# A change to a kernel

A Trainium2 kernel in raw Bass. Each change is traced through the code before it is run; then its result is given, and at the end why.

## The inputs

From the reference program:

~~~python
D_MODEL = 1024
BATCH = 1
SEQ = 256
DEPTH = 2
HEAD_DIM = 64
N_MIXERS = 4
GROUP_HEADS = D_MODEL // HEAD_DIM // N_MIXERS
GROUP_WIDTH = GROUP_HEADS * HEAD_DIM
MIX_WIDTH = N_MIXERS * GROUP_WIDTH
MLA_Q_RANK = 256
MLA_KV_RANK = 128
MLA_NOPE = 64
MLA_ROPE = 32
MLA_V = HEAD_DIM
DIL_CONFIGS = ((128, 1), (512, 4), (2048, 16))
DIFF_QK = HEAD_DIM // 2
DIFF_V = HEAD_DIM
D_FF_DENSE = 2816
N_EXPERTS = 8
TOP_K = 2
D_FF_EXPERT = 3584
N_DENSE = (DEPTH + 1) // 2
N_MOE = DEPTH // 2
ROPE_THETA = 10000.0
NORM_EPS = 1e-6
BLOCK = 128
NEG_INF = -1e30
IN_SIZES = (MLA_Q_RANK, MLA_KV_RANK, MLA_ROPE,
            GROUP_WIDTH, GROUP_WIDTH, GROUP_WIDTH,
            GROUP_WIDTH, GROUP_WIDTH, GROUP_WIDTH, GROUP_HEADS,
            GROUP_WIDTH, GROUP_WIDTH, GROUP_WIDTH)
IN_WIDTH = 2724
kernel_name = 'hybrid_parallel_group_decoder'
_drawn_inputs = setup_inputs
def setup_inputs(seed: int = 0) -> dict:
    key = jax.random.key(seed)
    ks = jax.random.split(key, 24)
    gain = lambda k, shape: 1.0 + _normal(k, shape, 0.01)
    return {
        'x': _normal(ks[0], (BATCH, SEQ, D_MODEL), 1.0),
        'g_mix': gain(ks[1], (DEPTH, D_MODEL)),
        'w_in': _normal(ks[2], (DEPTH, D_MODEL, IN_WIDTH), D_MODEL ** -0.5),
        'b_forget': _normal(ks[3], (DEPTH, GROUP_HEADS), 0.1),
        'g_q_lat': gain(ks[4], (DEPTH, MLA_Q_RANK)),
        'g_kv_lat': gain(ks[5], (DEPTH, MLA_KV_RANK)),
        'w_uq': _normal(ks[6], (DEPTH, MLA_Q_RANK, GROUP_HEADS * (MLA_NOPE + MLA_ROPE)), MLA_Q_RANK ** -0.5),
        'w_ukv': _normal(ks[7], (DEPTH, MLA_KV_RANK, GROUP_HEADS * (MLA_NOPE + MLA_V)), MLA_KV_RANK ** -0.5),
        'lambda_q1': _normal(ks[8], (DEPTH, DIFF_QK), 0.1),
        'lambda_k1': _normal(ks[9], (DEPTH, DIFF_QK), 0.1),
        'lambda_q2': _normal(ks[10], (DEPTH, DIFF_QK), 0.1),
        'lambda_k2': _normal(ks[11], (DEPTH, DIFF_QK), 0.1),
        'g_diff_sub': gain(ks[12], (DEPTH, DIFF_V)),
        'w_out': _normal(ks[13], (DEPTH, MIX_WIDTH, D_MODEL), MIX_WIDTH ** -0.5),
        'g_ffn': gain(ks[14], (DEPTH, D_MODEL)),
        'w_ffn_gate': _normal(ks[15], (N_DENSE, D_MODEL, D_FF_DENSE), D_MODEL ** -0.5),
        'w_ffn_up': _normal(ks[16], (N_DENSE, D_MODEL, D_FF_DENSE), D_MODEL ** -0.5),
        'w_ffn_down': _normal(ks[17], (N_DENSE, D_FF_DENSE, D_MODEL), D_FF_DENSE ** -0.5),
        'w_router': _normal(ks[18], (N_MOE, D_MODEL, N_EXPERTS), D_MODEL ** -0.5),
        'w_exp_gate': _normal(ks[19], (N_MOE, N_EXPERTS, D_MODEL, D_FF_EXPERT), D_MODEL ** -0.5),
        'w_exp_up': _normal(ks[20], (N_MOE, N_EXPERTS, D_MODEL, D_FF_EXPERT), D_MODEL ** -0.5),
        'w_exp_down': _normal(ks[21], (N_MOE, N_EXPERTS, D_FF_EXPERT, D_MODEL), D_FF_EXPERT ** -0.5),
        'g_final': gain(ks[22], (D_MODEL,)),
    }
def setup_inputs(seed=0):
    import zlib
    import numpy as np
    out = dict(_drawn_inputs(seed))
    spreads = {}
    factors = {'g_mix': 3.965,
     'g_q_lat': 8.0,
     'g_kv_lat': 8.0,
     'g_diff_sub': 16.034,
     'g_final': 31.929,
     'g_ffn': 5.279}
    for name, (base, spread) in spreads.items():
        noise = np.random.default_rng([zlib.crc32(name.encode()), seed]).standard_normal(out[name].shape)
        drawn = base * np.exp(spread * noise) if base else spread * noise
        out[name] = jnp.asarray(drawn.astype(out[name].dtype))
    for name, factor in factors.items():
        out[name] = (out[name] * factor).astype(out[name].dtype)
    return out
~~~

## The kernel

This version passes the check below. Parts that the changes do not touch are left out, as marked.

~~~python
import math
from contextlib import ExitStack
import concourse.bass as bass
import numpy as np
from concourse import mybir
F32 = mybir.dt.float32
F32R = mybir.dt.float32r
I32 = mybir.dt.int32
U32 = mybir.dt.uint32
ALU = mybir.AluOpType
ACT = mybir.ActivationFunctionType
AX = mybir.AxisListType
P = 128
D_MODEL, SEQ, DEPTH = 1024, 256, 2
TILES = SEQ // P
KC = D_MODEL // P
HEADS, HEAD_DIM = 4, 64
# ... lines 18 to 22 left out
D_FF, D_FF_EXPERT, EXPERTS = 2816, 3584, 8
# ... lines 24 to 32 left out
NZ = len(Z_COLS)
RING = 7
SLOT = 4096
FW = 512
FF_STEPS = -(-D_FF // FW)
EX_STEPS = D_FF_EXPERT // FW
EX_CHUNKS = 3 * EX_STEPS
# ... lines 40 to 100 left out
def _constants():
    p = np.arange(P)[:, None]
    d1 = P + p - np.arange(SEQ)[None, :]
    count = sum(((d1 >= 0) & (d1 % dil == 0) & (d1 <= win)).astype(int) for win, dil in DIL_CONFIGS)
    parts = [
# ... lines 106 to 114 left out
        ("empty", np.stack([0 * p, SEQ + p, 0 * p], axis=2).repeat(EXPERTS, axis=1).reshape(P, 3 * EXPERTS)),
    ]
    for half in (16, 32):
        inv = np.float32(10000.0) ** (-np.arange(half, dtype=np.float32) / np.float32(half))
        for t in range(TILES):
            ang = (np.arange(P, dtype=np.float32)[:, None] + P * t) * inv[None, :].astype(np.float32)
            parts += [(f"cos{half}_{t}", np.cos(ang)), (f"sin{half}_{t}", np.sin(ang)),
                      (f"nsin{half}_{t}", -np.sin(ang))]
    at = 0
    for name, a in parts:
        CONST[name] = (at, a.shape[1])
        at += a.shape[1]
    return np.ascontiguousarray(np.concatenate([a for _, a in parts], axis=1).astype(np.float32))
CONSTANTS = _constants()
ALL = slice(None)
def plan_chunks(w):
# ... lines 131 to 133 left out
    for l in range(DEPTH):
        for c in range(NZ):
# ... lines 136 to 139 left out
            if c == 2:
                chunks.append([(0, (KC, b - a + HEADS), slice(0, b - a), rows(w["w_in"][l][:, a:b])),
                               (0, (KC, b - a + HEADS), slice(b - a, None),
                                rows(w["w_in"][l][:, FCOL:FCOL + HEADS]))])
            else:
                chunks.append([(0, (KC, b - a), ALL, rows(w["w_in"][l][:, a:b]))])
        for h in range(2):
            chunks.append([(0, (KC, FW), ALL, rows(w["w_out"][l][:, h * FW:(h + 1) * FW]))])
        if l == 0:
            for kind, s in ff_order(FF_STEPS):
                a, b = s * FW, min((s + 1) * FW, D_FF)
                if kind == "d":
                    chunks.append([(0, ((b - a) // P, D_MODEL), ALL, rows(w["w_ffn_down"][0][a:b, :]))])
                else:
                    src = w["w_ffn_gate"] if kind == "g" else w["w_ffn_up"]
                    chunks.append([(0, (KC, b - a), ALL, rows(src[0][:, a:b]))])
    return chunks
def tasks(steps):
    order = ff_order(steps)
    out = {}
    for j in range(steps):
        at = order.index(("u", j))
        for what, n in (("silu", at), ("act", at + 1), ("parts", at + 2)):
            out.setdefault(min(n, len(order) - 1), []).append((what, j))
    return out
def ff_order(steps):
    out = []
    for s in range(steps):
        out += [("g", s), ("u", s)]
        if s:
            out.append(("d", s - 1))
    return out + [("d", steps - 1)]
UNITS = 4
EX_UNITS = 4 * EX_CHUNKS
assert EX_UNITS % UNITS == 0
# ... lines 175 to 179 left out
FF_AT = L_CHUNKS
L1_AT = L_CHUNKS + 3 * FF_STEPS
# ... lines 182 to 185 left out
EX_POS = {c: i for i, c in enumerate(ff_order(EX_STEPS))}
FF_POS = {c: FF_AT + i for i, c in enumerate(ff_order(FF_STEPS))}
HT_BASE = {0: 0, 2: 4, 3: 8}
def tile_half(n, b):
    return divmod(b, 2) if n % 2 else (b % 2, b // 2)
MIXER_CHUNKS = ["Z0", "Z1", "LM", "Z2", "Z3", "Z4", "Z5", "W0", "W1"]
def mixer_chunk(l, name):
# ... lines 193 to 201 stand in the diff
M1_SLOTS = (1, 2, 3, 0)
def slot_plan():
    ff = [FF_SLOTS[k % RING] for k in range(2 * RING)] + [4, 5, 6, 4]
    assert len(ff) == L1_AT - FF_AT
    return [m % RING_A for m in range(L_CHUNKS)] + ff + [M1_SLOTS[m % RING_A] for m in range(L_CHUNKS)]
SLOT_OF = slot_plan()
def chunk_slot(n):
    return SLOT_OF[n] if n < EX_AT else EX_SLOTS[(n - EX_AT) % RING]
def units_through(n):
    if FF_AT <= n < L1_AT:
        kind, s = ff_order(FF_STEPS)[n - FF_AT]
        return FF_UNIT[(kind, s)] + ff_quarters(s)
# ... lines 214 to 217 left out
def build(nc, w, out):
# ... lines 219 to 232 left out
    with ExitStack() as ctx:
        def sb(name, shape, dt=F32):
            return ctx.enter_context(nc.sbuf_tensor(name, shape, dt))
        def sem(name):
            return ctx.enter_context(nc.semaphore(name))
        ps = ctx.enter_context(nc.psum_tensor("ps", [P, 8, 512], F32))
# ... lines 239 to 242 left out
        split = sb("split", [P, UNITS, 2, 1024], F32R)
        hTs = sb("hTs", [P, 2, KC, SEQ], F32R)
        x = sb("x", [P, TILES, D_MODEL])
        hn = sb("hn", [P, TILES, D_MODEL])
        y = hn
        hT = sb("hT", [P, KC, SEQ])
        yTs = hTs
# ... lines 250 to 258 left out
        w_r = sb("w_r", [P, KC, EXPERTS])
# ... lines 260 to 288 left out
        wideT = mx("wideT", [P, 2, HEADS, SEQ])
        pairT = mx("pairT", [P, 2, 2, SEQ])
        E = mx("E", [P, 2, 1024])
        pT = mx("pT", [P, 2, 8, P])
        qA = z[:, :, 0:HEADS * QK_A]
        latn = E[:, :, :].rearrange("p a b -> p (a b)")[:, 0:TILES * 384].rearrange("p (t n) -> p t n", t=TILES)
        latT = pT[:, :, :, :].rearrange("p a b c -> p (a b c)")[:, 0:3 * SEQ].rearrange("p (c n) -> p c n", c=3)
        mixer_mem.close()
# ... lines 297 to 302 stand in the diff
        slots = sb("slots", [P, 2, TILES, EXPERTS])
        slot_f = sb("slot_f", [P, 2, TILES])
        slot_i = sb("slot_i", [P, 2, TILES], U32)
        facts = sb("facts", [P, 2, TILES, 3], U32)
        sel = sb("sel", [P, TILES, SLOTS])
        back_id = sb("back_id", [P, 1 + TILES])
        xgTs = [hTs[:, :, :, :].rearrange("p i c n -> p (i c n)")[:, b * 2 * KC * SLOTS:(b + 1) * 2 * KC * SLOTS].rearrange(
            "p (i c n) -> p i c n", i=2, c=KC) for b in range(2)]
        ex_actTs = [acts[:, :, b * FW:(b + 1) * FW].rearrange("p i (q n) -> p i q n", q=4) for b in range(2)]
        ex_act = [ff_act[:, b * FW:(b + 1) * FW] for b in range(2)]
        xg = hn[:, 0, :]
        ex_out = hn[:, 1, :]
        hn_d = nc.dram_tensor("hn_rows", (SEQ, D_MODEL), F32).ap()
        xy_d = nc.dram_tensor("xy_rows", (SEQ + P, D_MODEL), F32).ap()
# ... lines 317 to 370 left out
        hi_done = sem("hi_done")
        lo_done = sem("lo_done")
        unit_done = sem("unit_done")
        hTh_done = sem("hTh_done")
        hTl_done = sem("hTl_done")
        ff_sd = sem("ff_silu")
        ff_ad = sem("ff_act")
# ... lines 378 to 383 stand in the diff
        empty_done, empty_out = sem("empty_done"), sem("empty_out")
        hn_out, xy_out, xy_again = sem("hn_out"), sem("xy_out"), sem("xy_again")
        sel_done = sem("sel_done")
        slots_done = sem("slots_done")
        slots_out = sem("slots_out")
        meta_in = sem("meta_in")
        xg_in = sem("xg_in")
# ... lines 391 to 406 left out
        def gains(n):
            a = GAIN_AT["g_ffn" if n % 2 else "g_mix"] + (n // 2) * KC
            return g_cols[:, a:a + KC]
# ... lines 410 to 414 left out
        def mixer_part(l, j):
# ... lines 416 to 422 left out
            return n, ks, wid, slot_view(n, 0, (KC, wid))[:, ks[0]:ks[0] + 2, :]
# ... lines 424 to 430 left out
        def ex_unit(u, cols=1024):
            return split[:, u % UNITS, 0, 0:cols], split[:, u % UNITS, 1, 0:cols]
        def as_block(ap, n):
            return ap.rearrange("p (a b) -> p a b", a=n)
        def ff_parts(kind, s):
            n, nq = FF_POS[(kind, s)], ff_quarters(s)
            if kind == "d":
                w_c = slot_view(n, 0, (nq, D_MODEL))
                return [(FF_UNIT[(kind, s)] + q, w_c[:, q:q + 1, :]) for q in range(nq)]
            w_c = slot_view(n, 0, (KC, nq * P))
            return [(FF_UNIT[(kind, s)] + q, w_c[:, :, q * P:(q + 1) * P]) for q in range(nq)]
# ... lines 442 to 453 left out
        def _(sp):
# ... lines 455 to 475 left out
            for name in ("g_mix", "g_ffn"):
                a = GAIN_AT[name]
                first.append((g_rows[a:a + DEPTH * KC, :], w[name].rearrange("l (c p) -> (l c) p", p=P)))
# ... lines 479 to 485 left out
            for dst, src in first:
                sp.dma_start(dst, src).then_inc(first_in, 16)
# ... lines 488 to 499 left out
            for dst, src in small:
                sp.dma_start(dst, src).then_inc(small_in, 16)
# ... lines 502 to 507 left out
            def expert_chunk(i, e, c):
# ... lines 509 to 512 left out
                kind, s = ff_order(EX_STEPS)[c % EX_CHUNKS]
                if kind == "d":
                    dst = slot_view(n, 0, (4, D_MODEL))
                    src = down_w[:, bass.ds(e * FQ + 4 * s, 4), :]
                else:
                    dst = slot_view(n, 0, (KC, FW))
                    src = (gate_w if kind == "g" else up_w)[:, bass.ds(e * KC, KC), s * FW:(s + 1) * FW]
                sp.dma_start(dst, src).then_inc(slot_in[chunk_slot(n)], 16)
# ... lines 521 to 528 left out
            def store(r):
                for t in range(TILES):
                    sp.wait_ge(out_ready, r * TILES + t + 1)
                    sp.dma_start(out[0].rearrange("(t p) d -> p t d", p=P)[:, t, :], hn[:, t, :]).then_inc(stored, 16)
# ... lines 533 to 545 left out
        def _(pool):
# ... lines 547 to 551 left out
            def rsqrt_mean(dst, src, n, width, signal):
                link(pool.tensor_scalar(dst, src, 1.0 / n, EPS, ALU.mult, ALU.add))
                pool.tensor_tensor(dst, dst, half_neg[:, 0:width], ALU.pow).then_inc(signal, 1)
# ... lines 555 to 558 left out
            def rope_b_tile(l, t):
# ... lines 560 to 567 left out
                pool.tensor_tensor(v, a, b, ALU.add).then_inc(rope_b[l], 1)
            def mixer(l):
# ... lines 570 to 583 left out
                for t in range(TILES):
                    pool.wait_ge(z_done[l], 2 * 4 + t + 1)
                    q = z[:, t, QCOL:QCOL + GROUP].rearrange("p (h d) -> p h d", h=HEADS)
                    pool.tensor_scalar(qC[:, t, :, 0:HEAD_DIM], q, HEAD_DIM ** -0.5, None,
                                       ALU.mult).then_inc(augq_done[l], 1)
            def token_rows():
                for t in range(TILES):
                    pool.wait_ge(hn_done, TILES + t + 1)
                    pool.dma_start(hn_d[t * P:(t + 1) * P, :], hn[:, t, :]).then_inc(hn_out, 16)
# ... lines 593 to 610 left out
            def scatter(i):
                r, e = divmod(i, EXPERTS)
                pool.wait_ge(eo_done, 2 * (i + 1))
                pool.indirect_dma_start(xy_d, bass.IndirectOffsetOnAxis(ap=meta[:, r, e, 1:2], axis=0),
                                        ex_out, None, compute_op=ALU.add).then_inc(scattered, 16)
# ... lines 616 to 661 left out
        def _(act):
# ... lines 663 to 667 left out
            def squares(n, t):
                act.activation(hn[:, t, :], x[:, t, :], ACT.Square, accum_out=sumsq[:, n, t:t + 1]).then_inc(sq_done, 1)
            def norm(n):
# ... lines 671 to 675 left out
                if n == 1:
                    for b in range(4):
                        act.wait_ge(hT_ps, 4 * n + b + 1)
                        high(n, b, ps[:, 2 + b % 2, :].rearrange("p (c n) -> p c n", c=4))
                    dense_chunk("g", 0, 2, 4)
                else:
                    act.dma_start(xy_d[SEQ:SEQ + P, :], x[:, 0, :]).then_inc(xy_out, 16)
                    expert_chunk(0, 0, 2, 4)
            def mixer_high(l, j):
# ... lines 685 to 690 left out
                if v >= UNITS:
                    act.wait_ge(unit_done, v + 1 - UNITS)
                act.activation(as_block(ex_unit(v, 2 * wid)[0], 2), src, ACT.Copy).then_inc(hi_done, 1)
            def mixer(l):
                def z_chunk(c, t):
# ... lines 696 to 698 left out
                    else:
                        act.wait_ge(unit_done, mixer_unit(l, 4 * c + 3) + 1)
# ... lines 701 to 703 left out
                    if c == 2:
                        act.activation(z[:, t, FCOL:FCOL + HEADS], ps[:, t, b - a:b - a + HEADS], ACT.Copy, scale=rms)
                    if c == NZ - 1:
                        act.activation(kC[:, t, :, 0:HEAD_DIM], as_block(ps[:, t, 0:GROUP], HEADS), ACT.Copy,
# ... lines 708 to 710 left out
                    act.activation(z[:, t, a:b], ps[:, t, a - first:b - first], ACT.Copy,
# ... lines 712 to 720 left out
                def pt_copy(k, b):
                    act.wait_ge(pt_ps[l], pt_done(k) - pt_batches(k) + b + 1)
                    act.activation(pT[:, k % 2, 4 * b:4 * b + 4, :],
                                   ps[:, 7, :].rearrange("p (b n) -> p b n", b=4),
                                   ACT.Copy).then_inc(pt_ev[l], 1)
                def y_high(n):
# ... lines 727 to 732 left out
                    if step == "YB":
                        act.activation(yTs[:, 0, 2:4, :], bank.rearrange("p (c n) -> p c n", c=2),
                                       ACT.Copy).then_inc(yh_done[l], 1)
                    elif step == "Y0":
                        act.activation(yTs[:, 0, 6:8, tok], src[:, 0:2], ACT.Copy, scale=g_sub[:, l:l + 1])
                        act.activation(yTs[:, 0, 0:2, tok], src[:, 2:4], ACT.Copy).then_inc(yh_done[l], 1)
                    else:
                        act.activation(yTs[:, 0, 4:6, tok], src, ACT.Copy).then_inc(yh_done[l], 1)
                def latent_products(step, t):
                    if step == "LMq":
                        act.wait_ge(lm_ps[l], 2 * t + 1)
                        act.activation(qA[:, t, :], ps[:, LM_BANK[t], 0:HEADS * QK_A], ACT.Copy).then_inc(uq_done[l], 1)
                    else:
                        act.wait_ge(lm_ps[l], 2 * t + 2)
                        kv = ps[:, LM_BANK[t] + 1, :].rearrange("p (h d) -> p h d", h=HEADS)
                        act.activation(kA[:, t, :, 0:NOPE], kv[:, :, 0:NOPE], ACT.Copy)
                        act.activation(vA[:, t, :].rearrange("p (h d) -> p h d", h=HEADS),
                                       kv[:, :, NOPE:], ACT.Copy).then_inc(ukv_done[l], 1)
# ... lines 751 to 781 left out
                    elif step == "N":
                        expert_chunk(0, 0, at[0], at[0] + 1)
            def dense_chunk(kind, s, first=0, last=4):
                n = FF_POS[(kind, s)]
                if first == 0:
                    act.wait_ge(slot_in[chunk_slot(n)], landed[n])
                for v, src in ff_parts(kind, s)[first:last]:
                    if v >= UNITS:
# ... lines 790 to 795 stand in the diff
                                i * EX_LAND + (landed_ex[c % EX_CHUNKS] + (c // EX_CHUNKS) * EX_LAND))
                for u in range(first, last):
                    v = EX_BASE + 4 * c + u
                    act.wait_ge(unit_done, i * EX_UNITS + (v + 1 - UNITS))
                    act.activation(ex_unit(v)[0], ex_part(c, u), ACT.Copy).then_inc(hi_done, 1)
            def high(n, b, src):
                t, half = tile_half(n, b)
                act.activation(hTs[:, 0, 4 * half:4 * half + 4, t * P:(t + 1) * P], src, ACT.Copy).then_inc(hTh_done, 1)
            def high_hT(n, b):
                t, half = tile_half(n, b)
                act.wait_ge(hT_done, HT_BASE[n] + b + 1)
                high(n, b, hT[:, 4 * half:4 * half + 4, t * P:(t + 1) * P])
            def dense_ff():
                after = tasks(FF_STEPS)
                for n, (kind, s) in enumerate(ff_order(FF_STEPS)):
                    if n:
                        dense_chunk(kind, s)
# ... lines 813 to 828 stand in the diff
                if n >= 2:
                    act.wait_ge(actT_ps, n - 1)
                act.activation(ex_act[n % 2], ps[:, 0, :], ACT.Silu).then_inc(silu_done, 1)
            def act_high(n):
                act.wait_ge(actT_ps, n + 1)
                act.activation(ex_actTs[n % 2][:, 0], ps[:, 4 + n % 2, :].rearrange("p (q n) -> p q n", q=4),
                               ACT.Copy).then_inc(acth_done, 1)
            def token_high(i):
                act.wait_ge(xg_ps, i + 1)
                act.activation(xgTs[i % 2][:, 0], xg_bank(), ACT.Copy).then_inc(xgh_done, 1)
            def put_out(i, h):
                if h == 0:
                    act.wait_ge(unit_done, (i + 1) * EX_UNITS + EX_BASE)
# ... lines 842 to 846 left out
                act.activation(ex_out[:, xcols(h)], ps[:, 2 + h, :], ACT.Copy, scale=gate_of(i)).then_inc(eo_done, 1)
            def expert_items(first):
                after = tasks(EX_STEPS)
                last = first + EXPERTS - 1
                for i in range(first, last + 1):
                    for c in range(1, EX_CHUNKS):
# ... lines 853 to 862 left out
                        for what, j in after.get(c, ()):
                            if what == "silu":
                                silu(i * EX_STEPS + j)
                            elif what == "parts" and j < EX_STEPS - 1:
# ... lines 867 to 893 left out
            count = act.value_load(most_i[0:1, 0:1], min_val=0, max_val=SEQ)
# ... lines 895 to 901 left out
        def _(dve):
# ... lines 903 to 907 left out
            def turned(n, b):
# ... lines 909 to 911 left out
                dve.tensor_tensor(hT[:, 4 * half:4 * half + 4, t * P:(t + 1) * P],
                                  ps[:, 2 + b % 2, :].rearrange("p (c n) -> p c n", c=4), g,
                                  ALU.mult).then_inc(hT_done, 1)
            def token_rows(n, t):
                dve.wait_ge(grow_in, 16 if n == 1 else 32)
                dve.wait_ge(rstd_done, TILES * n + t + 1)
                dve.scalar_tensor_tensor(hn[:, t, :], x[:, t, :], rstd[:, n, t:t + 1], g_row[:, :],
                                         ALU.mult, ALU.mult).then_inc(hn_done, 1)
            def norm_ff():
                token_rows(1, 0)
                token_rows(1, 1)
                for b in range(4):
# ... lines 924 to 926 left out
                    low(hTs[:, 1, at[0], at[1]], ps[:, 2 + b % 2, :].rearrange("p (c n) -> p c n", c=4),
                        hTs[:, 0, at[0], at[1]], hTl_done)
# ... lines 929 to 931 left out
            def mixer_low(l, j):
                v = mixer_unit(l, j)
                _, _, wid, src = mixer_part(l, j)
                high, lo = ex_unit(v, 2 * wid)
                dve.wait_ge(hi_done, v + 1)
                low(as_block(lo, 2), src, as_block(high, 2), lo_done)
# ... lines 938 to 948 left out
            def mixer(l):
# ... lines 950 to 952 left out
                def latents():
# ... lines 954 to 968 left out
                    for t in range(TILES):
                        dve.tensor_scalar(latn[:, t, 0:Q_RANK], z[:, t, CQ:CQ + Q_RANK],
                                          lat_r[:, t, 0:1], None, ALU.mult)
                        dve.tensor_scalar(latn[:, t, Q_RANK:], z[:, t, CKV:CKV + KV_RANK],
                                          lat_r[:, t, 1:2], None, ALU.mult).then_inc(lat_done[l], 1)
# ... lines 974 to 989 left out
                def mask(k):
# ... lines 991 to 995 left out
                    dve.scalar_tensor_tensor(e, s, SCALE[g], bc(m, 1, [P, n, nk]), ALU.mult,
                                             ALU.add).then_inc(mask_done[l], 1)
# ... lines 998 to 1016 left out
                def output(k):
# ... lines 1018 to 1021 left out
                    dst = y[:, t, c0:c0 + nh * HEAD_DIM]
# ... lines 1023 to 1038 left out
                def squares_d():
                    dve.wait_ge(y_done[l], D_JOBS)
                    sq = tmp_a[:, :].rearrange("p (t h d) -> p t h d", t=TILES, h=HEADS)
                    link(dve.tensor_tensor(sq, yd, yd, ALU.mult))
                    dve.tensor_reduce(d_ss[:, :], tmp_a[:, :].rearrange("p (h d) -> p h d", h=8), AX.X,
                                      ALU.add).then_inc(d_sq[l], 1)
                def norm_d():
                    dve.wait_ge(d_rs[l], 1)
                    for t in range(TILES):
                        dve.tensor_tensor(yd[:, t], yd[:, t], bc(d_r[:, 4 * t:4 * t + 4], 2, [P, HEADS, HEAD_DIM]),
                                          ALU.mult).then_inc(yd_done[l], 1)
                def y_low(n):
# ... lines 1051 to 1055 left out
                    if step == "YB":
                        low(yTs[:, 1, 2:4, :], bank.rearrange("p (c n) -> p c n", c=2), yTs[:, 0, 2:4, :], bt_done[l])
                    elif step == "Y0":
                        dve.scalar_tensor_tensor(yTs[:, 1, 6:8, tok], src[:, 0:2], g_sub[:, l:l + 1],
                                                 yTs[:, 0, 6:8, tok].bitcast(F32), ALU.mult, ALU.subtract)
                        low(yTs[:, 1, 0:2, tok], src[:, 2:4], yTs[:, 0, 0:2, tok], bt_done[l])
                    else:
                        low(yTs[:, 1, 4:6, tok], src, yTs[:, 0, 4:6, tok], bt_done[l])
                def latents_turned(t):
                    src = batch(BATCH["LT"][t])[:, 0:3 * P].rearrange("p (c n) -> p c n", c=3)
                    a = GAIN_AT["latent"] + 3 * l
                    dve.tensor_tensor(latT[:, :, t * P:(t + 1) * P], src, bc(g_cols[:, a:a + 3], 2, [P, 3, P]),
                                      ALU.mult).then_inc(bt_done[l], 1)
# ... lines 1069 to 1080 left out
                def forget_sums():
                    src = batch(BATCH["CS"][0])[:, 0:TILES * HEADS].rearrange("p (t h) -> p t h", t=TILES)
                    dve.tensor_copy(qC[:, :, :, HEAD_DIM], src)
                    dve.tensor_scalar(kC[:, :, :, HEAD_DIM + 1], src, -1.0, None, ALU.mult).then_inc(bt_done[l], 1)
                def add_out(t, h):
                    if t == 0:
                        dve.wait_ge(w_ps[l], h + 1)
                    else:
                        dve.wait_ge(unit_done, mixer_unit(l, MIX_UNITS - 2 + h) + 1)
                    ins = dve.tensor_tensor(x[:, t, xcols(h)], x[:, t, xcols(h)], ps[:, W_BANK[h][t], :], ALU.add)
# ... lines 1091 to 1148 left out
                    elif step == "X":
                        add_out(*divmod(at[0], 2))
            def low(dst, src, high, signal):
                dve.tensor_tensor(dst, src, high.bitcast(F32), ALU.subtract).then_inc(signal, 1)
            def dense_chunk(kind, s, first=0, last=4):
                for v, src in ff_parts(kind, s)[first:last]:
                    n = src.shape[1]
# ... lines 1156 to 1161 stand in the diff
                    high, lo = ex_unit(v)
                    dve.wait_ge(hi_done, i * EX_UNITS + (v + 1))
                    low(lo, ex_part(c, u), high, lo_done)
            def low_hT(n, b):
                t, half = tile_half(n, b)
                dve.wait_ge(hTh_done, 4 * n + b + 1)
                at = (slice(4 * half, 4 * half + 4), slice(t * P, (t + 1) * P))
                low(hTs[:, 1, at[0], at[1]], hT[:, at[0], at[1]], hTs[:, 0, at[0], at[1]], hTl_done)
            def dense_ff():
                dense_chunk("g", 0, 2, 4)
                after = tasks(FF_STEPS)
                for n, (kind, s) in enumerate(ff_order(FF_STEPS)):
                    if n:
                        dense_chunk(kind, s)
                    for what, j in after.get(n, ()):
# ... lines 1177 to 1189 stand in the diff
                for t in range(TILES):
                    for h in range(2):
                        if (t, h) == (TILES - 1, 1):
                            dve.wait_ge(unit_done, FF_BASE + FF_UNITS)
                        else:
                            dve.wait_ge(ff_ps, 2 * t + h + 1)
                        ins = dve.tensor_tensor(x[:, t, xcols(h)], x[:, t, xcols(h)], ps[:, 4 + 2 * t + h, :], ALU.add)
                    ins.then_inc(x_done, 1)
            def route_tile(t):
                dve.wait_ge(logit_ps, t + 1)
                dve.wait_ge(rstd_done, TILES * 3 + t + 1)
                link(dve.tensor_scalar(logits[:, t, :], ps[:, t, 0:EXPERTS], rstd[:, 3, t:t + 1], None,
                                       ALU.mult))
# ... lines 1203 to 1209 left out
                dve.tensor_tensor(chosen[:, t, :], hot[:, 0, t, :], hot[:, 1, t, :], ALU.add).then_inc(chosen_done, 1)
            def place_tile(t):
                dve.wait_ge(rank_ps, t + 1)
                link(dve.tensor_tensor(place[:, t, :], ps[:, 4 + t, 0:EXPERTS], chosen[:, t, :], ALU.mult))
                dve.tensor_scalar(sel[:, t, :], cst("iota1"), place[:, t, 0:1], None, ALU.is_equal).then_inc(sel_done, 1)
            def slot_facts():
                dve.wait_ge(route_exp, 1)
                for j in range(2):
                    ins = dve.scalar_tensor_tensor(slots[:, j], place[:, :, :], float(EXPERTS),
                                                   bc(cst("iota8_m8"), 1, [P, TILES, EXPERTS]), ALU.mult, ALU.add)
                link(ins)
                for j in range(2):
                    ins = dve.tensor_tensor(slots[:, j], slots[:, j], hot[:, j], ALU.mult)
                link(ins)
                link(dve.tensor_reduce(slot_f[:, :, :], slots[:, :, :, :], AX.X, ALU.add))
# ... lines 1225 to 1228 left out
                link(dve.tensor_scalar(route[:, 2, :], route[:, 1, :], 1.0, None, ALU.add))
                gates = facts[:, :, :, 2].bitcast(F32)
                link(dve.reciprocal(gates[:, 0, :], route[:, 2, :]))
                dve.tensor_tensor(gates[:, 1, :], route[:, 1, :], gates[:, 0, :], ALU.mult).then_inc(slots_done, 1)
# ... lines 1233 to 1246 left out
            def back_rows():
                dve.wait_ge(meta_in, 16 * ROUNDS)
                link(dve.tensor_copy(back_id[:, 0:1], meta[:, 0, LAST_ITEM, 1:2]))
                for t in range(TILES):
                    ins = dve.tensor_scalar(back_id[:, t + 1:t + 2], back_id[:, 0:1], float(1 - P * t), None, ALU.add)
# ... lines 1252 to 1255 left out
            def act_times(n):
                i, j = divmod(n, EX_STEPS)
                dve.wait_ge(silu_done, n + 1)
                dve.wait_ge(unit_done, i * EX_UNITS + EX_BASE + 4 * EX_POS[("u", j)] + 4)
                dve.tensor_tensor(ex_act[n % 2], ex_act[n % 2], ps[:, 1, :], ALU.mult).then_inc(act_done, 1)
            def act_low(n):
                dve.wait_ge(acth_done, n + 1)
                low(ex_actTs[n % 2][:, 1], ps[:, 4 + n % 2, :].rearrange("p (q n) -> p q n", q=4),
                    ex_actTs[n % 2][:, 0], actl_done)
            def token_low(i):
                dve.wait_ge(xgh_done, i + 1)
                low(xgTs[i % 2][:, 1], xg_bank(), xgTs[i % 2][:, 0], xgT_done)
            def expert_items(first):
                after = tasks(EX_STEPS)
                last = first + EXPERTS - 1
                for i in range(first, last + 1):
                    for c in range(1, EX_CHUNKS):
# ... lines 1273 to 1282 left out
                        if "parts" in now:
                            act_low(now["parts"])
# ... lines 1285 to 1290 left out
            def add_last():
                dve.wait_ge(unit_done, EXPERTS * EX_UNITS + EX_BASE)
                dve.wait_ge(scattered, 16 * LAST_ITEM)
                dve.tensor_scalar(ex_out[:, xcols(1)], ps[:, 3, :], gate_of(LAST_ITEM), None, ALU.mult).then_inc(eo_done, 1)
                for t in range(TILES):
                    dve.wait_ge(x_back[t], 16)
                    for h in range(2):
                        dve.wait_ge(back_ps, 2 * t + h + 1)
                        ins = dve.tensor_tensor(x[:, t, xcols(h)], x[:, t, xcols(h)], ps[:, 4 * t + h, :], ALU.add)
                    ins.then_inc(x_done, 1)
            def final_rows(n):
                dve.wait_ge(grow_in, 48)
                for t in range(TILES):
                    dve.wait_ge(rstd_done, TILES * n + t + 1)
                    dve.scalar_tensor_tensor(hn[:, t, :], x[:, t, :], rstd[:, n, t:t + 1], g_row[:, :],
                                             ALU.mult, ALU.mult).then_inc(out_ready, 1)
# ... lines 1307 to 1348 left out
        def _(pe):
# ... lines 1350 to 1369 left out
            def three(dst, a, b, first, last):
                for i, (ia, ib) in enumerate(((0, 0), (0, 1), (1, 0))):
                    ins = pe.matmul(dst, a[ia], b[ib], start=(first and i == 0), stop=(last and i == 2))
                return ins
            def mixer(l):
# ... lines 1375 to 1383 left out
                def z_unit(j, tiles=range(TILES)):
                    c, u = divmod(j, 4)
                    ks, wid, parts = mixer_parts(j)
# ... lines 1387 to 1389 left out
                    for t in tiles:
# ... lines 1391 to 1401 left out
                        elif t == TILES - 1:
                            ins.then_inc(unit_done, 1)
                def w_unit(j):
                    h, _ = W_UNITS[j - 4 * NZ]
                    ks, _, parts = mixer_parts(j)
# ... lines 1407 to 1415 left out
                    ins.then_inc(unit_done, 1)
                def w_end(t):
                    pe.wait_ge(bt_done[l], BATCH["YC"][t] + 1)
                    for h in range(2):
                        ks, _, parts = mixer_parts(4 * NZ + 6 + h)
                        y_times_w(h, t, ks, parts).then_inc(unit_done if t else w_ps[l], 1)
# ... lines 1422 to 1575 left out
            def dense_ff():
                pe.wait_ge(hTl_done, 8)
                def down(q, t, h, parts, first, last):
                    a = q * SEQ + t * P
                    return three(ps[:, 4 + 2 * t + h, :], [acts[:, i, a:a + P] for i in range(2)],
                                 [p[:, xcols(h)] for p in parts], first, last)
                def last_down(nq):
                    units = []
                    for q in range(nq):
                        v = FF_UNIT[("d", FF_STEPS - 1)] + q
                        pe.wait_ge(lo_done, v + 1)
                        units.append(ex_unit(v))
                    for t in range(TILES):
                        for h in range(2):
                            for q, parts in enumerate(units):
                                ins = down(q, t, h, parts, False, q == nq - 1)
                                if (t, h) == (TILES - 1, 1):
                                    ins.then_inc(unit_done, 1)
                            if (t, h) != (TILES - 1, 1):
                                ins.then_inc(ff_ps, 1)
                for kind, s in ff_order(FF_STEPS):
# ... lines 1597 to 1606 stand in the diff
                    for q in range(nq):
                        v = FF_UNIT[(kind, s)] + q
                        pe.wait_ge(lo_done, v + 1)
                        parts = ex_unit(v)
                        if kind == "d":
                            for t in range(TILES):
# ... lines 1613 to 1623 stand in the diff
                for t in range(TILES):
                    pe.wait_ge(hT_done, HT_BASE[3] + 2 * t + 2)
                    for k in range(KC):
                        ins = pe.matmul(ps[:, t, 0:EXPERTS], hT[:, k, t * P:(t + 1) * P], w_r[:, k, :],
                                        start=(k == 0), stop=(k == KC - 1))
                    ins.then_inc(logit_ps, 1)
                for t in range(TILES):
# ... lines 1631 to 1634 left out
            def first_tokens():
                pe.wait_ge(hn_done, 2 * TILES)
                pe.wait_ge(sel_done, TILES)
                for c in range(KC):
                    for t in range(TILES):
                        ins = pe.matmul(xg_bank()[:, c, :], hn[:, t, c * P:(c + 1) * P], sel[:, t, :],
# ... lines 1641 to 1644 left out
            def turn_tokens(i):
                pe.wait_ge(xg_in, i * 16)
                pe.wait_ge(xgT_done, i)
                for c in range(KC):
# ... lines 1649 to 1654 left out
            def product(i, kind, j):
                n, bank = i * EX_STEPS + j, 0 if kind == "g" else 1
                if n:
                    pe.wait_ge(silu_done if kind == "g" else act_done, n)
                for u in range(4):
                    parts = unit(i, EX_POS[(kind, j)], u)
                    for k in range(2):
                        ins = three(ps[:, bank, :], [xgTs[i % 2][:, h, 2 * u + k, :] for h in range(2)],
                                    [p[:, k * FW:(k + 1) * FW] for p in parts],
                                    u == 0 and k == 0, u == 3 and k == 1)
                    ins.then_inc(unit_done, 1)
# ... lines 1666 to 1672 left out
            def down(i, j, quarters):
# ... lines 1674 to 1679 left out
                for q in quarters:
                    parts = unit(i, EX_POS[("d", j)], q)
                    for h in range(2):
                        ins = three(ps[:, 2 + h, :], [ex_actTs[n % 2][:, p, q, :] for p in range(2)],
                                    [p[:, xcols(h)] for p in parts],
                                    j == 0 and q == 0, j == EX_STEPS - 1 and q == 3)
                    ins.then_inc(unit_done, 1)
            def expert_items(first):
                after = tasks(EX_STEPS)
                last = first + EXPERTS - 1
                for i in range(first, last + 1):
                    pe.wait_ge(xgT_done, i + 1)
                    for c, (kind, s) in enumerate(ff_order(EX_STEPS)):
                        if c == TURN_AT and i < last:
                            turn_tokens(i + 1)
                        if kind == "d" and s == EX_STEPS - 2:
# ... lines 1696 to 1698 left out
                        elif kind == "d":
                            down(i, s, range(4))
                        else:
                            product(i, kind, s)
# ... lines 1703 to 1724 left out
            count = pe.value_load(most_i[0:1, 0:1], min_val=0, max_val=SEQ)
# ... lines 1726 to 1733 left out
GAIN_AT = {"g_mix": 0, "g_ffn": DEPTH * KC, "latent": 2 * DEPTH * KC, "g_diff_sub": 2 * DEPTH * KC + 3 * DEPTH}
GAIN_ROWS = 2 * DEPTH * KC + 4 * DEPTH
# ... lines 1736 to 1750 left out
~~~

## The check

Each version is built for the chip and then run in the instruction-level simulator with its race detector on. The run must end, and the outputs must be finite and agree with the reference within bounds. A version can fail by a data race, a semaphore race, a deadlock, NaN or inf, wrong values, a read of memory that it has not written, or a refusal by the build. The simulator fills memory that was never written with NaN and refuses most reads of bytes that still belong to an earlier tile.

## Change 1, to the kernel above

~~~diff
--- before.py
+++ after.py
@@ -193,9 +193,12 @@
     return (L1_AT if l else 0) + MIXER_CHUNKS.index(name)
 def mixer_unit(l, j):
     return (M1_BASE if l else 0) + j
+def ff_sums(s, q):
+    return 4 * s + q + 1
 def ff_quarters(s):
     return min(4, (D_FF - s * FW) // P)
 FF_UNIT = {c: FF_BASE + sum(ff_quarters(s) for _, s in ff_order(FF_STEPS)[:i]) for i, c in enumerate(ff_order(FF_STEPS))}
+FF_SUM_OF = {FF_UNIT[(kind, s)] + q: (kind, s, q) for kind, s in ff_order(FF_STEPS) if kind != "d" for q in range(ff_quarters(s))}
 RING_A = 4
 FF_SLOTS = (1, 2, 4, 5, 6, 3, 0)
 EX_SLOTS = (2, 3, 4, 5, 6, 0, 1)
@@ -297,6 +300,9 @@
         ring_b = sb("ring_b", [P, RING - RING_A, SLOT])
         acts = sb("acts", [P, 2, 4 * SEQ], F32R)
         ff_act = sb("ff_act", [P, 4 * SEQ])
+        ff_gate = sb("ff_gate", [P, 4 * SEQ])
+        ff_up = hn[:, 0, :]
+        ff_acts = (ff_act, ff_gate)
         chosen = sb("chosen", [P, TILES, EXPERTS])
         place = sb("place", [P, TILES, EXPERTS])
         place_2 = sb("place_2", [P, TILES, 1])
@@ -378,6 +384,8 @@
         ff_ah = sem("ff_ah")
         ff_al = sem("ff_al")
         ff_ps = sem("ff_ps")
+        ff_gs, ff_us = sem("ff_gate_sum"), sem("ff_up_sum")
+        ff_gr, ff_ur = sem("ff_gate_rest"), sem("ff_up_rest")
         logit_ps, top_done, route_exp, chosen_done = sem("logit_ps"), sem("top_done"), sem("route_exp"), sem("chosen_done")
         rank_ps, count_ps, count_done = sem("rank_ps"), sem("count_ps"), sem("count_done")
         grow_in = sem("grow_in")
@@ -790,6 +798,16 @@
                         act.wait_ge(unit_done, v + 1 - UNITS)
                     dst = ex_unit(v, src.shape[1] * src.shape[2])[0]
                     act.activation(as_block(dst, src.shape[1]), src, ACT.Copy).then_inc(hi_done, 1)
+                    if v - UNITS in FF_SUM_OF:
+                        product_rest(*FF_SUM_OF[v - UNITS])
+            def product_rest(kind, s, q):
+                act.wait_ge(unit_done, FF_UNIT[(kind, s)] + q + 1)
+                if kind == "g" and s >= 2:
+                    act.wait_ge(ff_al, s - 1)
+                elif kind == "u" and s:
+                    act.wait_ge(ff_ad, s)
+                dst = (ff_acts[s % 2] if kind == "g" else ff_up)[:, q * SEQ:(q + 1) * SEQ]
+                act.activation(dst, ps[:, q, SEQ:2 * SEQ], ACT.Copy).then_inc(ff_gr if kind == "g" else ff_ur, 1)
             def expert_chunk(i, c, first=0, last=4):
                 if first == 0:
                     act.wait_ge(slot_in[chunk_slot(EX_AT + c)],
@@ -813,16 +831,13 @@
                     for what, j in after.get(n, ()):
                         nq = ff_quarters(j)
                         if what == "silu":
-                            act.wait_ge(unit_done, FF_UNIT[("g", j)] + nq)
-                            if j:
-                                act.wait_ge(ff_al, j)
-                            act.activation(ff_act[:, 0:nq * SEQ].rearrange("p (b n) -> p b n", n=512),
-                                           ps[:, 0:nq // 2, :], ACT.Silu).then_inc(ff_sd, 1)
+                            act.wait_ge(ff_gs, ff_sums(j, nq - 1))
+                            act.activation(ff_acts[j % 2][:, 0:nq * SEQ], ff_acts[j % 2][:, 0:nq * SEQ], ACT.Silu).then_inc(ff_sd, 1)
                         elif what == "parts":
                             act.wait_ge(ff_ad, j + 1)
                             if j:
                                 act.wait_ge(unit_done, FF_UNIT[("d", j - 1)] + ff_quarters(j - 1))
-                            act.activation(acts[:, 0, 0:nq * SEQ], ff_act[:, 0:nq * SEQ], ACT.Copy).then_inc(ff_ah, 1)
+                            act.activation(acts[:, 0, 0:nq * SEQ], ff_acts[j % 2][:, 0:nq * SEQ], ACT.Copy).then_inc(ff_ah, 1)
             def silu(n):
                 i, j = divmod(n, EX_STEPS)
                 act.wait_ge(unit_done, i * EX_UNITS + EX_BASE + 4 * EX_POS[("g", j)] + 4)
@@ -1156,6 +1171,12 @@
                     high, lo = ex_unit(v, n * src.shape[2])
                     dve.wait_ge(hi_done, v + 1)
                     low(as_block(lo, n), src, as_block(high, n), lo_done)
+                    if v - UNITS in FF_SUM_OF:
+                        product_sum(*FF_SUM_OF[v - UNITS])
+            def product_sum(kind, s, q):
+                dve.wait_ge(ff_gr if kind == "g" else ff_ur, ff_sums(s, q))
+                dst = (ff_acts[s % 2] if kind == "g" else ff_up)[:, q * SEQ:(q + 1) * SEQ]
+                dve.tensor_tensor(dst, dst, ps[:, q, 0:SEQ], ALU.add).then_inc(ff_gs if kind == "g" else ff_us, 1)
             def expert_chunk(i, c, first=0, last=4):
                 for u in range(first, last):
                     v = EX_BASE + 4 * c + u
@@ -1177,13 +1198,12 @@
                         nq = ff_quarters(j)
                         if what == "act":
                             dve.wait_ge(ff_sd, j + 1)
-                            dve.wait_ge(unit_done, FF_UNIT[("u", j)] + nq)
-                            dve.tensor_tensor(ff_act[:, 0:nq * SEQ].rearrange("p (b n) -> p b n", n=512),
-                                              ff_act[:, 0:nq * SEQ].rearrange("p (b n) -> p b n", n=512),
-                                              ps[:, 2:2 + nq // 2, :], ALU.mult).then_inc(ff_ad, 1)
+                            dve.wait_ge(ff_us, ff_sums(j, nq - 1))
+                            dve.tensor_tensor(ff_acts[j % 2][:, 0:nq * SEQ], ff_acts[j % 2][:, 0:nq * SEQ], ff_up[:, 0:nq * SEQ],
+                                              ALU.mult).then_inc(ff_ad, 1)
                         elif what == "parts":
                             dve.wait_ge(ff_ah, j + 1)
-                            low(acts[:, 1, 0:nq * SEQ], ff_act[:, 0:nq * SEQ], acts[:, 0, 0:nq * SEQ], ff_al)
+                            low(acts[:, 1, 0:nq * SEQ], ff_acts[j % 2][:, 0:nq * SEQ], acts[:, 0, 0:nq * SEQ], ff_al)
                 mixer_low(1, 0)
                 mixer_low(1, 1)
                 dve.wait_ge(x_done, 2)
@@ -1597,10 +1617,6 @@
                     nq = ff_quarters(s)
                     if kind == "d":
                         pe.wait_ge(ff_al, s + 1)
-                    elif kind == "g" and s:
-                        pe.wait_ge(ff_sd, s)
-                    elif s:
-                        pe.wait_ge(ff_ad, s)
                     if (kind, s) == ("d", FF_STEPS - 1):
                         last_down(nq)
                         continue
@@ -1613,11 +1629,16 @@
                                 for h in range(2):
                                     ins = down(q, t, h, parts, s == 0 and q == 0, False)
                         else:
-                            first = 0 if kind == "g" else 2
-                            dst = ps[:, first + q // 2, (q % 2) * SEQ:(q % 2 + 1) * SEQ]
+                            if kind == "u":
+                                pe.wait_ge(ff_gs, ff_sums(s, q))
+                            elif s:
+                                pe.wait_ge(ff_us, ff_sums(s - 1, q))
+                            high, lo = parts
                             for k in range(KC):
-                                ins = three(dst, [p[:, k * P:(k + 1) * P] for p in parts],
-                                            [hTs[:, i, k, :] for i in range(2)], k == 0, k == KC - 1)
+                                pe.matmul(ps[:, q, :].rearrange("p (i n) -> p i n", i=2), high[:, k * P:(k + 1) * P],
+                                          hTs[:, :, k, :], start=(k == 0), stop=False)
+                                ins = pe.matmul(ps[:, q, 0:SEQ], lo[:, k * P:(k + 1) * P], hTs[:, 0, k, :],
+                                                start=False, stop=(k == KC - 1))
                         ins.then_inc(unit_done, 1)
             def router():
                 pe.wait_ge(small_in, SMALL_IN)
~~~

### Trace

1. The hunks, in order.
 - Helpers: `ff_sums(s, q)` gives 4s+q+1. `FF_SUM_OF` maps each gate or up unit number to (kind, s, q).
 - Buffers: `ff_gate` is new, [P, 1024] F32, 4 KiB per partition. `ff_up` is `hn[:, 0, :]`. `ff_acts` is the pair (`ff_act`, `ff_gate`).
 - Semaphores: `ff_gs`, `ff_us`, `ff_gr`, `ff_ur`.
 - ACT `dense_chunk`: after splitting unit v, it calls `product_rest` for unit v-4, which copies the upper half of PSUM bank q to SBUF.
 - ACT `dense_ff`: silu now runs in place in SBUF and waits on `ff_gs`. "parts" reads `ff_acts[j % 2]`.
 - DVE `dense_chunk`: after the low part of unit v, it calls `product_sum` for unit v-4, which adds the lower half of bank q.
 - DVE `dense_ff`: "act" multiplies by `ff_up` after waiting on `ff_us`. "parts" uses `ff_acts`.
 - PE: the `ff_sd`/`ff_ad` waits go. New waits on `ff_gs`/`ff_us` precede each unit, and two matmuls per k fill bank q.

2. Unit numbers. `D_FF` 2816 and `FW` 512 give `FF_STEPS` 6. `ff_quarters` is 4 for s=0..4, and (2816-2560)//128 = 2 for s=5. `ff_order` by chunk index: 0 g0, 1 u0, 2 g1, 3 u1, 4 d0, 5 g2, 6 u2, 7 d1, 8 g3, 9 u3, 10 d2, 11 g4, 12 u4, 13 d3, 14 g5, 15 u5, 16 d4, 17 d5. Unit offsets from `FF_BASE`: g0 0-3, u0 4-7, g1 8-11, u1 12-15, d0 16-19, g2 20-23, u2 24-27, d1 28-31, g3 32-35, u3 36-39, d2 40-43, g4 44-47, u4 48-51, d3 52-55, g5 56-57, u5 58-59, d4 60-63, d5 64-65.

3. PE arithmetic. The first matmul takes `hTs[:, :, k, :]`, 2×256 = 512 columns, into a whole 2 KiB bank with `start=(k == 0)`. The second adds lo·high into columns 0..255 with start false. The Trainium skill's PSUM page says a `first_mm` matmul clears the bank's bits and that its writes set them, so the second accumulates. Lower half is high·high + lo·high; upper half is high·low. Their sum is the three products of the old `three`. A moving operand of 512 is within the limit.

4. PSUM reuse. Does a bank get overwritten before it is drained? u(s,q) waits `ff_gs` at 4s+q+1, and g(s,q) waits `ff_us` at 4(s-1)+q+1. Each sum follows its rest through `ff_gr`/`ff_ur`, and the rest follows `unit_done`. ACT's read, DVE's read and PE's next write of bank q are therefore chained. Down products use banks 4 to 7. No conflict.

5. SBUF reuse. `product_rest("g", s>=2)` waits `ff_al` at s-1, so the step s-2 data in the same half of the pair has been consumed by DVE's low; ACT's own earlier copy precedes that through `ff_ah`. `product_rest("u", s>=1)` waits `ff_ad` at s, after the multiply that read `ff_up`. `ff_up` lies on `hn[:, 0, :]`, which held the normalised rows; the first write comes after a `unit_done` for a gate unit, and PE's `dense_ff` starts with `pe.wait_ge(hTl_done, 8)`, which follows the turned rows. Every part of `ff_gate` read at step 1 is first written by the rests of g1. These accesses are ordered.

6. First trips by hand. ACT at chunk 1 splits units 4..7 and calls the rest of g0 q=0..3; DVE sums them, `ff_gs` reaches 4. Silu(0) comes after chunk 1 and waits `ff_sums(0, 3)` = 4: met. Chunk 2 (units 8..11) drains u0, so `ff_us` is 4, and act(0) after chunk 2 passes. Chunk 3 (12..15) drains g1, and silu(1) needs 8: met. Chunk 4 (16..19) drains u1 after `ff_ad` 1, already issued by DVE at chunk 2; act(1) at chunk 4 passes.

7. A middle trip, s=2. Chunk 6 splits 24..27 and drains g2 20..23, with `ff_al` 1 available from parts(0) at chunk 3. Silu(2) wants 12: met. Chunk 7 splits 28..31, drains u2, and act(2) at chunk 7 passes. The same pattern holds to s=4: chunk 12 drains 44..47, and silu(4) wants 20; chunk 13 drains 48..51.

8. The last trip. Does the lag of four units still match when a chunk has two? `tasks` puts silu(5) at index `order.index(("u", 5))` = 15. ACT at chunk 14 splits 56, 57; v-4 is 52, 53, which are d3 and absent from `FF_SUM_OF`. At chunk 15 it splits 58, 59; v-4 is 54, 55, again d3. No rest of g5 has run. The g5 units 56, 57 are drained only when v is 60 and 61, in `dense_chunk("d", 4)`, chunk 16.

9. What silu(5) waits for. After chunk 15 ACT runs `act.wait_ge(ff_gs, ff_sums(j, nq - 1))` with j=5, nq=2: 4·5+1+1 = 22. The sums so far are 5·4 = 20. Sums 21 and 22 come from DVE `product_sum("g", 5, 0)` and `("g", 5, 1)`, which wait `ff_gr` at 21 and 22. Only ACT's `product_rest` increments `ff_gr`, and those two calls lie after silu(5) on ACT's own queue, which the Trainium skill describes as strict FIFO.

10. Can another engine release it? DVE passes chunk 15 and at chunk 16 waits `hi_done` for unit 60, which ACT has not issued. PE at u5 unit 58 waits `ff_gs` 21 and stops. Nothing else increments `ff_gs` or `ff_gr`. ACT waits on DVE, which waits on ACT: a closed cycle on every schedule.

11. Build side. `ff_gate` adds 4 KiB per partition; the other allocations are partly left out, so the total cannot be formed. The new ACT and DVE operands are accesses to PSUM and SBUF in F32, legal for both; GpSimd is not involved.

12. Weighing. The arithmetic and the buffer orders of the steady state hold. The two-quarter last step breaks the four-unit lag, so silu(5) waits for sums whose inputs ACT copies later. That is certain and precedes any output. The unseen space total is the only competing risk. A deadlock is the forecast.

Verdict before the run: it deadlocks (chance of passing: 3 in 100).

### Result

The version deadlocked.

~~~text
DeadlockException: Deadlock detected!
simulate(): machine quiescent with 53 timeline(s) still parked — deadlock:
  core 0 I-11613: parked on SemWait { wait: SyncWait { sync_type: semaphore, id: 202, ant_name: Some("ff_gate_sum"), wait_mode: sem_ge_imm, wait_value: Some(21), wait_reg: None }, receive_overhead_ns: 29 }
  core 0 I-1
~~~

## Trying a fix

Steps 8 to 10 of the trace found this fault. The message's `ff_gate_sum` at 21 fits `pe.wait_ge(ff_gs, ff_sums(5, 0))` of unit 58; `silu(5)` needs 22. The message is cut after its first parked line. `silu(5)` must come after chunk 16; the other silus keep their places.

~~~diff
--- before.py
+++ after.py
@@ -160,5 +160,6 @@
     for j in range(steps):
         at = order.index(("u", j))
-        for what, n in (("silu", at), ("act", at + 1), ("parts", at + 2)):
+        late = int(steps == FF_STEPS and j == steps - 1)
+        for what, n in (("silu", at + late), ("act", at + 1), ("parts", at + 2)):
             out.setdefault(min(n, len(order) - 1), []).append((what, j))
     return out
~~~

Chunk 16 splits 60 to 63, which drains 56 to 59, so `ff_gs` and `ff_us` both reach 22. Silu(5) then passes on ACT, and act(5), already placed after chunk 16 on DVE, follows it. Parts(5) stays at chunk 17. `EX_STEPS` is 7, so the expert schedule is untouched. No space is added. The remaining risk is a fault after the dense layer that the deadlock hid, such as reuse of `ff_gate` or `hn`. Chance of passing: 85 in 100.

The patched version passed the check.

The run confirms that the late `silu(5)` ends the deadlock and that no fault stood behind it in the simulator; the patched version was not run on a chip. It cures the fault and keeps the whole change. Given up: silu(5) ahead of the splits of 60 to 63 on ACT. The test `steps == FF_STEPS` relies on 6 differing from 7. Silu(5) need not come after chunk 16, as the try says: with g5 drained in chunk 15 on ACT and DVE it could keep its place.

## Why change 1 failed

The deciding rule comes from the code: a wait must not precede, on one queue, the instruction whose result it needs. A chip would hang too, since the waits are instructions and the Trainium skill calls ScalarE's queue strict FIFO; not run there. The earlier kernel had silu wait on `unit_done`, which only PE raises in the printed lines, and on `ff_al` of the step before.

The trace in hindsight. Step 8 decided it, by testing the four-unit lag against the two-quarter last chunk; steps 9 and 10 closed the cycle. Step 1 is loose where it puts the new waits before each unit, since the g0 units and the down units have none. The patched version keeps `ff_gate`, the `ff_up` alias and the two-matmul product, so the space doubt of step 11 is settled by the build, and the simulator reported no race against the orders in steps 4 and 5.

To carry over. When a change drains work a fixed number of units late, recount the lag at a short last chunk, and check that each engine issues the drain before any wait on its own queue that needs the drain's result, directly or through another engine.
